# Index-key layout and index-score matmuls of the sparse attention reworked to half-height contractions

A Trainium2 kernel in Tile, reviewed for correctness before it was run.

## The reference

~~~python
import jax, jax.numpy as jnp
from jax import lax
import numpy as np
D_MODEL = 2048
BATCH = 1
SEQ = 256
DEPTH = 2
HEAD_DIM = 128
D_MIX = D_MODEL
N_HEADS_A = 10
N_HEADS_B = 6
N_HEADS_C = 8
N_HEADS_D = 8
IDX_HEADS = 16
IDX_DIM = 64
TOPK_MAX = 256
DILATED = ((128, 1), (512, 4), (2048, 16))
BLOCK = 128
ROPE_THETA = 10000.0
EPS = 1e-6
A_Q = N_HEADS_A * HEAD_DIM
IDX_Q = IDX_HEADS * IDX_DIM
B_W = N_HEADS_B * HEAD_DIM
C_W = N_HEADS_C * HEAD_DIM
D_W = N_HEADS_D * HEAD_DIM
SPLIT0 = (A_Q, HEAD_DIM, HEAD_DIM, IDX_Q, IDX_DIM, IDX_HEADS, B_W, B_W, B_W, D_MIX)
SPLIT1 = (C_W, C_W, C_W, D_W, D_W, D_W, N_HEADS_D, D_MIX)
IN0 = sum(SPLIT0)
IN1 = sum(SPLIT1)
kernel_name = 'hybrid_dsa_dilated_stickbreak_fox'
F32 = jnp.float32
def rmsnorm(x, g):
    xf = x.astype(F32)
    y = xf * lax.rsqrt(jnp.mean(xf * xf, axis=-1, keepdims=True) + EPS)
    return (y * g.astype(F32)).astype(x.dtype)
def rope(t, pos):
    half = t.shape[-1] // 2
    inv = ROPE_THETA ** (-jnp.arange(half, dtype=F32) / half)
    ang = pos.astype(F32)[:, None] * inv[None, :]
    cos = jnp.cos(ang)[None, :, None, :]
    sin = jnp.sin(ang)[None, :, None, :]
    tf = t.astype(F32)
    t1, t2 = tf[..., :half], tf[..., half:]
    return jnp.concatenate([t1 * cos - t2 * sin, t2 * cos + t1 * sin], axis=-1).astype(t.dtype)
def split_cols(t, sizes):
    offs, acc = [], 0
    for s in sizes[:-1]:
        acc += s
        offs.append(acc)
    return jnp.split(t, offs, axis=-1)
def blocks_to_seq(out):
    nb, bsz, q, h, d = out.shape
    return out.transpose(1, 0, 2, 3, 4).reshape(bsz, nb * q, h, d)
def dsa_attention(q, k, v, iq, ik, iw):
    S = q.shape[1]
    topk = min(TOPK_MAX, S // 4)
    key_pos = jnp.arange(S)
    ikf = ik.astype(F32)
    def block(b):
        start = b * BLOCK
        qb = lax.dynamic_slice_in_dim(q, start, BLOCK, axis=1)
        iqb = lax.dynamic_slice_in_dim(iq, start, BLOCK, axis=1).astype(F32)
        iwb = lax.dynamic_slice_in_dim(iw, start, BLOCK, axis=1).astype(F32)
        qpos = start + jnp.arange(BLOCK)
        dots = jnp.einsum('bqhd,bsd->bqhs', iqb, ikf) * (IDX_DIM ** -0.5)
        score = jnp.einsum('bqh,bqhs->bqs', iwb * (IDX_HEADS ** -0.5), jax.nn.relu(dots))
        causal = key_pos[None, :] <= qpos[:, None]
        score = jnp.where(causal[None], score, -jnp.inf)
        _, sel = lax.top_k(score, topk)
        valid = sel <= qpos[None, :, None]
        ks = jax.vmap(lambda kk, ii: kk[ii])(k, sel)
        vs = jax.vmap(lambda vv, ii: vv[ii])(v, sel)
        logits = jnp.einsum('bqhd,bqkd->bqhk', qb, ks).astype(F32) * (HEAD_DIM ** -0.5)
        logits = jnp.where(valid[:, :, None, :], logits, -jnp.inf)
        p = jax.nn.softmax(logits, axis=-1)
        return jnp.einsum('bqhk,bqkd->bqhd', p.astype(v.dtype), vs)
    return blocks_to_seq(lax.map(block, jnp.arange(S // BLOCK)))
def strided_band(q, k, v, dil, steps):
    bsz, S, H, hd = q.shape
    L = S // dil
    nb = -(-L // BLOCK)
    Lp = nb * BLOCK
    def to_blocks(t):
        t = t.reshape(bsz, L, dil, H, hd).transpose(0, 2, 1, 3, 4)
        t = jnp.pad(t, ((0, 0), (0, 0), (0, Lp - L), (0, 0), (0, 0)))
        return t.reshape(bsz, dil, nb, BLOCK, H, hd)
    def with_prev(t):
        prev = jnp.pad(t, ((0, 0), (0, 0), (1, 0), (0, 0), (0, 0), (0, 0)))[:, :, :-1]
        return jnp.concatenate([prev, t], axis=3)
    qb = to_blocks(q)
    kk = with_prev(to_blocks(k))
    vv = with_prev(to_blocks(v))
    logits = jnp.einsum('brnqhd,brnkhd->brnhqk', qb, kk).astype(F32) * (HEAD_DIM ** -0.5)
    qi = jnp.arange(BLOCK)[:, None] + BLOCK
    ki = jnp.arange(2 * BLOCK)[None, :]
    dist = qi - ki
    band = (dist >= 0) & (dist <= steps)
    blk = jnp.arange(nb)[:, None, None]
    valid = band[None] & ((ki[None] >= BLOCK) | (blk > 0))
    logits = jnp.where(valid[None, None, :, None], logits, -jnp.inf)
    m = jnp.max(logits, axis=-1, keepdims=True)
    p = jnp.exp(logits - m)
    l = jnp.sum(p, axis=-1, keepdims=True)
    o = jnp.einsum('brnhqk,brnkhd->brnhqd', p, vv.astype(F32)) / l
    lse = (m + jnp.log(l))[..., 0]
    o = o.transpose(0, 1, 2, 4, 3, 5).reshape(bsz, dil, Lp, H, hd)[:, :, :L]
    o = o.transpose(0, 2, 1, 3, 4).reshape(bsz, S, H, hd)
    lse = lse.transpose(0, 1, 2, 4, 3).reshape(bsz, dil, Lp, H)[:, :, :L]
    lse = lse.transpose(0, 2, 1, 3).reshape(bsz, S, H)
    return o, lse
def dilated_attention(q, k, v):
    outs, lses = [], []
    for window, dil in DILATED:
        o, lse = strided_band(q, k, v, dil, window // dil)
        outs.append(o)
        lses.append(lse)
    alpha = jax.nn.softmax(jnp.stack(lses, axis=0), axis=0)
    o = jnp.einsum('pbsh,pbshd->bshd', alpha, jnp.stack(outs, axis=0))
    return o.astype(q.dtype)
def stick_breaking_attention(q, k, v):
    S = q.shape[1]
    key_pos = jnp.arange(S)
    def block(b):
        start = b * BLOCK
        qb = lax.dynamic_slice_in_dim(q, start, BLOCK, axis=1)
        qpos = start + jnp.arange(BLOCK)
        z = jnp.einsum('bqhd,bshd->bhqs', qb, k).astype(F32) * (HEAD_DIM ** -0.5)
        before = (key_pos[None, :] < qpos[:, None])[None, None]
        log_1m = jnp.where(before, jax.nn.log_sigmoid(-z), 0.0)
        tail = lax.cumsum(log_1m, axis=3, reverse=True) - log_1m
        w = jnp.where(before, jnp.exp(jax.nn.log_sigmoid(z) + tail), 0.0)
        return jnp.einsum('bhqs,bshd->bqhd', w.astype(v.dtype), v)
    return blocks_to_seq(lax.map(block, jnp.arange(S // BLOCK)))
def forgetting_attention(q, k, v, log_f):
    S = q.shape[1]
    key_pos = jnp.arange(S)
    c = jnp.cumsum(log_f.astype(F32), axis=1).transpose(0, 2, 1)
    def block(b):
        start = b * BLOCK
        qb = lax.dynamic_slice_in_dim(q, start, BLOCK, axis=1)
        cb = lax.dynamic_slice_in_dim(c, start, BLOCK, axis=2)
        qpos = start + jnp.arange(BLOCK)
        logits = jnp.einsum('bqhd,bshd->bhqs', qb, k).astype(F32) * (HEAD_DIM ** -0.5)
        logits = logits + (cb[..., :, None] - c[..., None, :])
        causal = (key_pos[None, :] <= qpos[:, None])[None, None]
        p = jax.nn.softmax(jnp.where(causal, logits, -jnp.inf), axis=-1)
        return jnp.einsum('bhqs,bshd->bqhd', p.astype(v.dtype), v)
    return blocks_to_seq(lax.map(block, jnp.arange(S // BLOCK)))
def layer_even(x, norm_g, w_in, w_out):
    bsz, S, _ = x.shape
    pos = jnp.arange(S)
    h = rmsnorm(x, norm_g)
    qa, ka, va, iq, ik, iw, qb, kb, vb, gate = split_cols(h @ w_in, SPLIT0)
    qa = rope(qa.reshape(bsz, S, N_HEADS_A, HEAD_DIM), pos)
    ka = rope(ka.reshape(bsz, S, 1, HEAD_DIM), pos)[:, :, 0]
    iq = rope(iq.reshape(bsz, S, IDX_HEADS, IDX_DIM), pos)
    ik = rope(ik.reshape(bsz, S, 1, IDX_DIM), pos)[:, :, 0]
    o_a = dsa_attention(qa, ka, va, iq, ik, iw)
    qb = rope(qb.reshape(bsz, S, N_HEADS_B, HEAD_DIM), pos)
    kb = rope(kb.reshape(bsz, S, N_HEADS_B, HEAD_DIM), pos)
    vb = vb.reshape(bsz, S, N_HEADS_B, HEAD_DIM)
    o_b = dilated_attention(qb, kb, vb)
    y = jnp.concatenate([o_a.reshape(bsz, S, A_Q), o_b.reshape(bsz, S, B_W)], axis=-1)
    return x + (y * jax.nn.silu(gate)) @ w_out
def layer_odd(x, norm_g, w_in, b_f, w_out):
    bsz, S, _ = x.shape
    h = rmsnorm(x, norm_g)
    qc, kc, vc, qd, kd, vd, fl, gate = split_cols(h @ w_in, SPLIT1)
    shp_c = (bsz, S, N_HEADS_C, HEAD_DIM)
    shp_d = (bsz, S, N_HEADS_D, HEAD_DIM)
    o_c = stick_breaking_attention(qc.reshape(shp_c), kc.reshape(shp_c), vc.reshape(shp_c))
    log_f = jax.nn.log_sigmoid(fl.astype(F32) + b_f.astype(F32))
    o_d = forgetting_attention(qd.reshape(shp_d), kd.reshape(shp_d), vd.reshape(shp_d), log_f)
    y = jnp.concatenate([o_c.reshape(bsz, S, C_W), o_d.reshape(bsz, S, D_W)], axis=-1)
    return x + (y * jax.nn.silu(gate)) @ w_out
def setup_inputs(seed: int = 0) -> dict:
    key = jax.random.key(seed)
    ks = jax.random.split(key, 10)
    nrm = jax.random.normal
    return {
        'x': nrm(ks[0], (BATCH, SEQ, D_MODEL), F32),
        'norm0': 1.0 + 0.02 * nrm(ks[1], (D_MODEL,), F32),
        'w_in0': nrm(ks[2], (D_MODEL, IN0), F32) * D_MODEL ** -0.5,
        'w_out0': nrm(ks[3], (D_MIX, D_MODEL), F32) * D_MIX ** -0.5,
        'norm1': 1.0 + 0.02 * nrm(ks[4], (D_MODEL,), F32),
        'w_in1': nrm(ks[5], (D_MODEL, IN1), F32) * D_MODEL ** -0.5,
        'b_f1': 2.0 + 0.5 * nrm(ks[6], (N_HEADS_D,), F32),
        'w_out1': nrm(ks[7], (D_MIX, D_MODEL), F32) * D_MIX ** -0.5,
        'norm_f': 1.0 + 0.02 * nrm(ks[8], (D_MODEL,), F32),
    }
def reference(x, norm0, w_in0, w_out0, norm1, w_in1, b_f1, w_out1, norm_f):
    for i in range(DEPTH):
        if i % 2 == 0:
            x = layer_even(x, norm0, w_in0, w_out0)
        else:
            x = layer_odd(x, norm1, w_in1, b_f1, w_out1)
    return rmsnorm(x, norm_f)
_drawn_inputs = setup_inputs
def setup_inputs(seed=0):
    import zlib
    import numpy as np
    out = dict(_drawn_inputs(seed))
    spreads = {}
    factors = {'norm0': 3.924, 'norm1': 5.709, 'norm_f': 2.864}
    for name, (base, spread) in spreads.items():
        noise = np.random.default_rng([zlib.crc32(name.encode()), seed]).standard_normal(out[name].shape)
        drawn = base * np.exp(spread * noise) if base else spread * noise
        out[name] = __import__('jax').numpy.asarray(drawn.astype(out[name].dtype))
    for name, factor in factors.items():
        out[name] = (out[name] * factor).astype(out[name].dtype)
    return out
~~~

## The kernel before

This version passed the check below.

~~~python
import numpy as np
import concourse.bass as bass
import concourse.tile as tile
from concourse import mybir
from concourse._compat import with_exitstack
F32 = mybir.dt.float32
BF16 = mybir.dt.bfloat16
F32R = mybir.dt.float32r
AF = mybir.ActivationFunctionType
OP = mybir.AluOpType
PSUM = bass.MemoryType.PSUM
P = 128
NT = 2
SEQ = 256
D = 2048
KT = D // P
HD = 128
HA, HB, HC, HDD = 10, 6, 8, 8
NI, DI = 16, 64
TOPK = 64
EPS = 1e-6
BIG = 1.0e30
O0 = np.cumsum([0, HA * HD, HD, HD, NI * DI, DI, NI, HB * HD, HB * HD, HB * HD]).tolist()
O1 = np.cumsum([0, HC * HD, HC * HD, HC * HD, HDD * HD, HDD * HD, HDD * HD, HDD]).tolist()
ORDER0 = ["B0", "K", "I0", "I1", "B1", "B2", "B3", "A0", "A2", "A4", "A6", "A8", "B4", "B5"]
ORDER1 = ["C0", "F1", "G1"] + [f"C{h}" for h in range(2, HC)] + [f"D{h}" for h in range(HDD)]
YPOS = {}
for _n in ORDER0:
    if _n[0] in "AB":
        for _j in range(2 if _n[0] == "A" else 1):
            YPOS[f"{_n[0]}{int(_n[1]) + _j}"] = len(YPOS)
def _inter(base, dim):
    half = dim // 2
    r = np.empty(dim, np.int64)
    r[0::2] = base + np.arange(half)
    r[1::2] = base + half + np.arange(half)
    return r
def _run_of(base, h):
    return np.arange(base + h * HD, base + (h + 1) * HD)
def _cols0(n):
    qa, ka, va, iq, ik, iw, qb, kb, vb, g = O0
    h = int(n[1:] or 0)
    if n == "K":
        p = [_inter(ka, HD), _run_of(va, 0), _inter(ik, DI), np.arange(iw, iw + NI)]
    elif n[0] == "I":
        p = [_inter(iq + (8 * h + i) * DI, DI) for i in range(8)]
    elif n[0] == "B":
        p = [_inter(qb + h * HD, HD), _inter(kb + h * HD, HD), _run_of(vb, h), _run_of(g, HA + h)]
    else:
        p = [_inter(qa + h * HD, HD), _inter(qa + (h + 1) * HD, HD), _run_of(g, h), _run_of(g, h + 1)]
    return np.concatenate(p)
def _cols1(n):
    qc, kc, vc, qd, kd, vd, fl, g = O1
    h = int(n[1:])
    if n[0] == "F":
        p = [_run_of(qc, h), _run_of(kc, h), np.arange(fl, fl + HDD)]
    elif n[0] == "G":
        p = [_run_of(vc, h), _run_of(g, h)]
    elif n[0] == "C":
        p = [_run_of(qc, h), _run_of(kc, h), _run_of(vc, h), _run_of(g, h)]
    else:
        p = [_run_of(qd, h), _run_of(kd, h), _run_of(vd, h), _run_of(g, HC + h)]
    return np.concatenate(p)
FIRST = (1, 1, 2, 2, 2, 2, 2, 2, 2)
REST = (4, 4, 4, 4)
def _plan(widths, first):
    out, off = [], 0
    for i, w in enumerate(widths):
        pc, kt = [], 0
        for n in (FIRST if (first and i == 0) else REST):
            pc.append((off, kt, n))
            off += P * n * w
            kt += n
        out.append((w, pc))
    return out
def _tile_w(w, cols, plan):
    parts = []
    for c, (_, pc) in zip(cols, plan):
        wc = w[:, c]
        for _, kt, n in pc:
            parts.append(wc[kt * P:(kt + n) * P].reshape(n, P, -1).transpose(1, 0, 2).reshape(-1))
    return np.ascontiguousarray(np.concatenate(parts))
C0 = [_cols0(n) for n in ORDER0]
C1 = [_cols1(n) for n in ORDER1]
CO = [np.arange(i * 512, (i + 1) * 512) for i in range(4)]
PL0 = _plan([len(c) for c in C0], True)
PL1 = _plan([len(c) for c in C1], False)
PLO = _plan([512] * 4, False)
ROWS0 = np.concatenate([_run_of(0, int(n[1]) + (HA if n[0] == "B" else 0)) for n in YPOS])
CW = 1792
RW = 1280
def _consts():
    q = np.arange(P)[:, None]
    k = np.arange(P)[None, :]
    f = np.float32
    tri = (q <= k).astype(f)
    one = np.ones((P, P), f)
    ntri = -(q >= k).astype(f)
    caus = np.where(k <= q, 0.0, BIG).astype(f)
    nmask = np.concatenate([caus, np.zeros((P, P), f), caus], 1)
    def dil(d):
        c = (d >= 0) & (d <= 128)
        c = c.astype(np.int64) + ((d >= 0) & (d % 4 == 0)) + ((d >= 0) & (d % 16 == 0))
        return np.where(c > 0, -np.log(np.maximum(c, 1).astype(np.float64)), BIG).astype(f)
    bmask = np.concatenate([dil(q - k), dil(q + P - np.arange(SEQ)[None, :])], 1)
    sm = np.where(q < k, 0.0, -BIG).astype(f)
    smask = np.concatenate([sm, np.zeros((P, P), f), sm], 1)
    return np.ascontiguousarray(np.concatenate([np.eye(P, dtype=f), tri, one, ntri, -one, nmask, bmask, smask], 1))
def _rope():
    f = np.float32
    pos = np.arange(SEQ).astype(f)
    def tab(dim):
        half = dim // 2
        inv = (f(10000.0) ** (-np.arange(half, dtype=f) / f(half))).astype(f)
        ang = pos[:, None] * inv[None, :]
        c, s = np.cos(ang).astype(f), np.sin(ang).astype(f)
        return np.repeat(c, 2, 1), np.stack([-s, s], -1).reshape(SEQ, dim)
    c, s = tab(HD)
    sc = f(-(HD ** -0.5))
    t = np.concatenate([c * sc, c, s * sc, s], 1).astype(f)
    ci, si = tab(DI)
    t = np.concatenate([t, ci, si], 1)
    return np.ascontiguousarray(t.reshape(NT, P, -1).transpose(1, 0, 2).reshape(P, -1))
PHASE = 512
@with_exitstack
def trunk(ctx, tc, x, xT, g1, w0, wo0, w1, wo1, bf, gf, consts, rope, out):
    nc = tc.nc
    cp = ctx.enter_context(tc.tile_pool(name="cp", bufs=1))
    wp = ctx.enter_context(tc.tile_pool(name="wp", bufs=3))
    hp = ctx.enter_context(tc.tile_pool(name="hp", bufs=2))
    dr = ctx.enter_context(tc.tile_pool(name="dr", bufs=1, space=bass.MemoryType.DRAM))
    pj = ctx.enter_context(tc.tile_pool(name="pj", bufs=2, space=PSUM))
    pa = ctx.enter_context(tc.tile_pool(name="pa", bufs=2, space=PSUM))
    ctx.enter_context(tc.manual_schedule())
    xh, xl = (cp.tile([P, KT, SEQ], F32R, name=n, align_bytes=PHASE) for n in ("xh", "xl"))
    home = [cp.tile([P, KT * SEQ], F32, name=f"w0{n}", tag=n, align_bytes=PHASE) for n in ("yh", "yl")]
    ys = []
    cons = cp.tile([P, CW], F32, name="cons")
    rt = cp.tile([P, NT, RW // 2], F32, name="rt")
    xs = cp.tile([P, NT, D], F32, name="xs")
    x0 = hp.tile([P, KT + SEQ], F32, name="x0", tag="u2", bufs=1)
    g0 = x0[:, 0:KT]
    gn1 = cp.tile([P, KT], F32, name="gn1")
    bfs = cp.tile([P, HDD], F32, name="bfs")
    ident = cons[:, 0:128]
    tri1 = cons[:, 128:384]
    tri = cons[:, 128:256]
    ones = cons[:, 256:384]
    ntri = cons[:, 384:512]
    nones = cons[:, 512:640]
    nmask = cons[:, 640:1024]
    bmask = cons[:, 1024:1408]
    smask = cons[:, 1408:1792]
    ss = cp.tile([P, 3, NT, 5], F32, name="ss")
    rstd = cp.tile([P, 3, NT], F32, name="rstd")
    mhalf = cp.tile([P, NT], F32, name="mhalf")
    nc.vector.memset(ss, 0.0)
    ssp = cp.tile([P, 1], F32, name="ssp")
    hr0 = cp.tile([P, NT], F32, name="hr0")
    rr = cp.tile([P, 2, NT], F32, name="rr")
    nr1 = cp.tile([P, NT], F32, name="nr1")
    vA = hp.tile([P, NT, P], F32, name="vA", tag="vt", bufs=1)
    kA = hp.tile([P, P], F32, name="kA", tag="kA", bufs=1)
    kAh = hp.tile([P, SEQ], F32R, name="kAh", tag="kAh", bufs=1)
    kAl = hp.tile([P, SEQ], F32R, name="kAl", tag="kAl", bufs=1)
    ikh = hp.tile([P, 2, SEQ], F32R, name="ikh", tag="ikh", bufs=1)
    ikl = hp.tile([P, 2, SEQ], F32R, name="ikl", tag="ikl", bufs=1)
    iw = cp.tile([P, NT, NI], F32, name="iw")
    score = cp.tile([P, 384], F32, name="score")
    nbA = score
    logf = cp.tile([P, NT, HDD], F32, name="logf")
    cq = cp.tile([P, NT, HDD], F32, name="cq")
    cT = score[0:HDD, 0:SEQ]
    cp.tile([P, 88], F32, name="fill")
    cTd = dr.tile([HDD, SEQ], F32, name="cTd")
    r0, r1, r2 = rstd[:, 0, :], rstd[:, 1, :], rstd[:, 2, :]
    BLK = ((0, slice(0, P)), (1, slice(P, 384)))
    jobs = [(w0, PL0[i], n, 0) for i, n in enumerate(ORDER0)]
    jobs += [(wo0, PLO[i], f"P{i}", 1) for i in range(4)]
    jobs += [(w1, PL1[i], n, 0) for i, n in enumerate(ORDER1)]
    jobs += [(wo1, PLO[i], f"Q{i}", 1) for i in range(4)]
    pieces, halves = [], []
    for ji, (wd, (w, pc), _, _) in enumerate(jobs):
        for off, kt0, n in pc:
            for j0 in range(0, n, 2):
                halves.append((ji, len(pieces), kt0 + j0, j0, min(2, n - j0)))
            pieces.append((wd, off, n, w))
    raws, parts = {}, {}
    st = {"load": 0, "split": 0}
    def load():
        i = st["load"]
        if i == len(pieces):
            return
        st["load"] += 1
        wd, off, n, w = pieces[i]
        if i < len(FIRST):
            kt = sum(FIRST[:i])
            load_xT(kt)
            raws[i] = home[kt // 8][:, (kt % 8) * w:(kt % 8 + n) * w]
        else:
            raws[i] = wp.tile([P, n * w], F32, name="raw", tag="raw")
        q = nc.scalar if i == 0 else nc.sync
        q.dma_start(raws[i], wd[off:off + P * n * w].rearrange("(p f) -> p f", p=P))
        if i == len(FIRST):
            nc.sync.dma_start(rt.rearrange("p a b -> p (a b)"), rope)
            for th in range(NT):
                nc.sync.dma_start(xs[:, th, :], x[th * P:(th + 1) * P, :])
        if i == len(FIRST) + 1:
            nc.sync.dma_start(cons, consts)
    def split(upto):
        while st["split"] < min(upto, len(halves)):
            i = st["split"]
            st["split"] += 1
            ji, pi, kt, j0, m = halves[i]
            w = pieces[pi][3]
            if jobs[ji][2] == "Q3" and kt < 8:
                hi = xh.rearrange("p a b -> p (a b)")[:, kt * w:(kt + m) * w]
                lo = xl.rearrange("p a b -> p (a b)")[:, kt * w:(kt + m) * w]
            else:
                hi = wp.tile([P, m * w], F32R, name="whi", tag="whi", bufs=4)
                lo = wp.tile([P, m * w], F32R, name="wlo", tag="wlo", bufs=4)
            if ji == 0:
                feed0(kt, m)
            rw = raws[pi][:, j0 * w:(j0 + m) * w]
            nc.scalar.activation(hi, rw, AF.Copy)
            nc.vector.tensor_tensor(lo, rw, hi.bitcast(F32), op=OP.subtract)
            parts[i] = (hi, lo)
            if (i + 1 == len(halves) or halves[i + 1][1] != pi) and (pi >= len(FIRST) - 1 or kt + m == 10):
                load()
    side = []
    clock = {"t": 0.0}
    def start(g):
        n = next(g, None)
        if n is not None:
            side.append([g, n])
    def advance(by):
        for e in list(side):
            e[1] -= by
            if e[1] <= 0:
                try:
                    e[1] = next(e[0])
                except StopIteration:
                    side.remove(e)
    def tick(w):
        clock["t"] += w / 512
        if clock["t"] >= 0.99:
            clock["t"] -= 1.0
            advance(1)
    AHEAD = 3
    hidx = [0]
    def product(o, a, b, wh, wl, kt):
        nc.tensor.matmul(o, a, wh, start=(kt == 0), stop=False)
        nc.tensor.matmul(o, a, wl, start=False, stop=False)
        nc.tensor.matmul(o, b, wh, start=False, stop=(kt == KT - 1))
    def project(ji):
        _, (w, _), name, which = jobs[ji]
        ah, al = ys if which else (xh, xl)
        ps = [pj.tile([P, 512], F32, name=f"pj{th}", tag=f"pj{th}") for th in range(NT)]
        mine = [i for i in range(hidx[0], len(halves)) if halves[i][0] == ji]
        hidx[0] = mine[-1] + 1
        def kts(i, ths, cs=slice(0, w)):
            _, _, kt0, _, m = halves[i]
            hi, lo = parts[i]
            for j in range(m):
                kt = kt0 + j
                for th in ths:
                    t = slice(th * P, (th + 1) * P)
                    product(ps[th][:, cs], ah[:, kt, t], al[:, kt, t], hi[:, j * w:(j + 1) * w][:, cs],
                            lo[:, j * w:(j + 1) * w][:, cs], kt)
                tick(w * len(ths) / 2)
        if name == "Q3":
            for i in mine:
                split(i + 1 + AHEAD)
                kts(i, (0,))
            finish(ps, 0)
            for c2 in range(2):
                if c2:
                    ps[1] = pj.tile([P, 512], F32, name="pj1", tag="pj1")
                for i in mine:
                    kts(i, (1,), slice(c2 * 256, (c2 + 1) * 256))
                tail(ps, c2)
            finish(ps, 1)
            return ps
        for i in mine:
            split(i + 1 + AHEAD)
            kts(i, (0, 1))
        return ps
    def rotate(dst, src, cos, sin, r, m):
        n = r * m
        t1 = hp.tile([P, 512], F32, name="rot1", tag="rt1")
        t2 = hp.tile([P, 512], F32, name="rot2", tag="rt2")
        pair = lambda a: a.rearrange("p (r m two) -> p r m two", r=r, two=2)
        wide = lambda a: a.rearrange("p (r m) -> p r m", r=r)
        cb = cos.unsqueeze(1).to_broadcast([P, r, m]) if r > 1 else wide(cos)
        sb = sin.rearrange("p (m two) -> p m two", two=2).unsqueeze(1)
        sb = sb.to_broadcast([P, r, m // 2, 2]) if r > 1 else pair(sin)
        nc.vector.tensor_tensor(wide(t1[:, 0:n]), wide(src), cb, op=OP.mult)
        nc.vector.tensor_tensor(pair(t2[:, 0:n]), pair(src)[:, :, :, ::-1], sb, op=OP.mult)
        nc.gpsimd.tensor_tensor(dst, t1[:, 0:n], t2[:, 0:n], op=OP.add)
    def turn(srcs):
        pt = pa.tile([P, 512], F32, name="tp", tag="tp", bufs=2)
        for i, s in enumerate(srcs):
            nc.tensor.transpose(pt[:, i * P:(i + 1) * P], s, ident)
        return pt
    def qk_turned(srcs):
        pt = turn(srcs)
        f = hp.tile([P, 256], F32, name="qkf", tag="qkf", bufs=1)
        hi = hp.tile([P, 384], F32R, name="qkh", tag="qkh", bufs=1)
        lo = hp.tile([P, 384], F32R, name="qkl", tag="qkl", bufs=1)
        nc.scalar.activation(hi, pt[:, P:512], AF.Copy)
        nc.scalar.activation(f, pt[:, 0:256], AF.Copy)
        nc.vector.tensor_tensor(lo, pt[:, P:512], hi.bitcast(F32), op=OP.subtract)
        return f, hi, lo
    def three(o, ah, al, bh, bl):
        nc.tensor.matmul(o, ah, bh, start=True, stop=False)
        nc.tensor.matmul(o, ah, bl, start=False, stop=False)
        nc.tensor.matmul(o, al, bh, start=False, stop=True)
    def qk_of(t):
        f, hi, lo = t
        return f[:, 0:P], f[:, P:256], hi[:, 256:384], lo[:, 256:384], hi[:, 0:256], lo[:, 0:256]
    def weigh_out(pT, vs, u, sc, kt):
        po = pa.tile([P, SEQ], F32, name="o", tag="o", bufs=1)
        nc.tensor.matmul(po[:, 0:P], pT[0], vs[0], start=True, stop=True)
        nc.tensor.matmul(po[:, P:SEQ], pT[1], vs[0], start=True, stop=False)
        nc.tensor.matmul(po[:, P:SEQ], pT[2], vs[1], start=False, stop=True)
        y = hp.tile([P, SEQ], F32, name="y", tag="y", bufs=2)
        for th in range(NT):
            t = slice(th * P, (th + 1) * P)
            nc.vector.scalar_tensor_tensor(y[:, t], po[:, t], sc[:, th:th + 1], u[:, t], op0=OP.mult, op1=OP.mult)
        yield 2 if kt == KT - 1 else 3
        pt = turn([y[:, 0:P], y[:, P:SEQ]])
        yh, yl = ys
        nc.scalar.activation(yh[:, kt, :], pt[:, 0:SEQ], AF.Copy)
        nc.vector.tensor_tensor(yl[:, kt, :], pt[:, 0:SEQ], yh[:, kt, :].bitcast(F32), op=OP.subtract)
    def softmax_head(qk, nb, vs, u, rs, kt):
        q0, k0, q1h, q1l, kh, kl = qk
        pS = pa.tile([P, 384], F32, name="s", tag="s", bufs=1)
        nc.tensor.matmul(pS[:, 0:P], q0, k0, start=True, stop=True)
        three(pS[:, P:384], q1h, q1l, kh, kl)
        sn = hp.tile([P, 384], F32, name="sn", tag="sn", bufs=2)
        nm = hp.tile([P, NT], F32, name="nm", tag="nm", bufs=2)
        pr = hp.tile([P, 384], F32, name="pr", tag="pr", bufs=2)
        l = hp.tile([P, NT], F32, name="l", tag="l", bufs=2)
        for th, s in BLK:
            nc.vector.tensor_tensor_reduce(sn[:, s], pS[:, s], nb[:, s], op0=OP.add, op1=OP.min, scale=1.0,
                                           scalar=3.0e38, accum_out=nm[:, th:th + 1])
            nc.scalar.activation(pr[:, s], sn[:, s], AF.Exp, scale=-1.0, bias=nm[:, th:th + 1],
                                 accum_out=l[:, th:th + 1])
        yield 3
        pt = turn([pr[:, 0:P], pr[:, P:SEQ], pr[:, SEQ:384]])
        pT = hp.tile([P, 384], F32, name="pT", tag="pT", bufs=2)
        nc.scalar.activation(pT, pt[:, 0:384], AF.Copy)
        sc = hp.tile([P, NT], F32, name="sc", tag="sc", bufs=2)
        nc.vector.reciprocal(sc, l)
        nc.vector.tensor_tensor(sc, sc, rs, op=OP.mult)
        yield 2
        yield from weigh_out([pT[:, i * P:(i + 1) * P] for i in range(3)], vs, u, sc, kt)
    def sumsq(i, th, c):
        j = hp.tile([P, 512], F32, name="sq", tag="rt1")
        nc.scalar.activation(j, xs[:, th, c * 512:(c + 1) * 512], AF.Square, accum_out=ss[:, i, th, c:c + 1])
    def norm(i, ths=slice(0, NT)):
        r = rstd[:, i, ths]
        nc.vector.tensor_reduce(r, ss[:, i, ths, :], axis=mybir.AxisListType.X, op=OP.add)
        nc.vector.tensor_scalar(r, r, 1.0 / D, EPS, op0=OP.mult, op1=OP.add)
        nc.gpsimd.tensor_tensor(r, r, mhalf[:, ths], op=OP.pow)
    xst = {}
    def load_xT(kt):
        if kt == 0:
            nc.sync.dma_start(x0, xT[:, 0:KT + SEQ])
            return
        n = 1 if kt == 1 else 2
        if kt == 1:
            for c, k0 in enumerate((1, 9)):
                t = wp.tile([P, 8, SEQ], F32, name="xst", tag="raw")
                for j in range(min(8, KT - k0)):
                    xst[k0 + j] = t[:, j, :]
                xst["ab"[c]] = t
        for k in range(kt, kt + n):
            if k == kt or k == 9:
                m = min(kt + n, 9 if k < 9 else KT) - k
                t, j = (xst["a"], k - 1) if k < 9 else (xst["b"], k - 9)
                nc.sync.dma_start(t[:, j:j + m, :].rearrange("p a b -> p (a b)"),
                                  xT[:, KT + k * SEQ:KT + (k + m) * SEQ])
    def feed0(kt, m):
        for k in range(kt, kt + m):
            a = xst[k] if k else x0[:, KT:]
            if k == 0:
                nc.vector.tensor_scalar(xh[:, k, :], a, g0[:, k:k + 1], None, op0=OP.mult)
            else:
                nc.scalar.activation(xh[:, k, :], a, AF.Copy, scale=g0[:, k:k + 1])
            nc.vector.scalar_tensor_tensor(xl[:, k, :], a, g0[:, k:k + 1], xh[:, k, :].bitcast(F32),
                                           op0=OP.mult, op1=OP.subtract)
    def norm0():
        for th in range(NT):
            for c in range(4):
                sumsq(0, th, c)
                if c % 2:
                    yield 1
        norm(0)
        for th in range(NT):
            nc.vector.tensor_scalar(rt[:, th, :], rt[:, th, :], r0[:, th:th + 1], None, op0=OP.mult)
        nc.vector.tensor_scalar(hr0, r0, 0.5, None, op0=OP.mult)
    def head_b(ps, h):
        qk = hp.tile([P, 512], F32, name="qk", tag="qk")
        v = hp.tile([P, NT, P], F32, name="v", tag="v")
        u = hp.tile([P, SEQ], F32, name="u", tag="u")
        tg = hp.tile([P, SEQ], F32, name="tg", tag="tg")
        for th in range(NT):
            t = slice(th * P, (th + 1) * P)
            rotate(qk[:, th * 256:(th + 1) * 256], ps[th][:, 0:256], rt[:, th, 0:256], rt[:, th, 256:512], 1, 256)
            nc.scalar.activation(tg[:, t], ps[th][:, 384:512], AF.Tanh, scale=hr0[:, th:th + 1])
            nc.scalar.activation(v[:, th], ps[th][:, 256:384], AF.Copy, scale=r0[:, th:th + 1])
        for th in range(NT):
            t = slice(th * P, (th + 1) * P)
            nc.vector.scalar_tensor_tensor(u[:, t], tg[:, t], 1.0, ps[th][:, 384:512], op0=OP.add, op1=OP.mult)
        yield 4
        t = qk_turned([qk[:, 0:P], qk[:, P:256], qk[:, 384:512], qk[:, 256:384]])
        yield 2
        yield from softmax_head(qk_of(t), bmask, [v[:, 0], v[:, 1]], u, hr0, YPOS[f"B{h}"])
    def keys_a(ps):
        kr = hp.tile([P, 512], F32, name="kr", tag="qk")
        for th in range(NT):
            rotate(kr[:, th * P:(th + 1) * P], ps[th][:, 0:P], rt[:, th, P:2 * P], rt[:, th, 3 * P:4 * P], 1, P)
            o = 256 + th * P
            rotate(kr[:, o:o + DI], ps[th][:, 256:320], rt[:, th, 512:576], rt[:, th, 576:640], 1, DI)
            nc.gpsimd.tensor_copy(kr[:, o + DI:o + P], kr[:, o:o + DI])
            nc.scalar.activation(vA[:, th, :], ps[th][:, P:2 * P], AF.Copy, scale=r0[:, th:th + 1])
            nc.vector.tensor_scalar(iw[:, th, :], ps[th][:, 320:336], r0[:, th:th + 1], None, op0=OP.mult)
        yield 4
        pt = turn([kr[:, i * P:(i + 1) * P] for i in range(4)])
        nc.scalar.activation(kA, pt[:, 0:P], AF.Copy)
        nc.scalar.activation(kAh, pt[:, 0:256], AF.Copy)
        nc.vector.tensor_tensor(kAl, pt[:, 0:256], kAh.bitcast(F32), op=OP.subtract)
        for j in range(2):
            d = slice(j * DI, (j + 1) * DI)
            nc.scalar.activation(ikh[d, j], pt[d, 256:512], AF.Copy)
            nc.vector.tensor_tensor(ikl[d, j], pt[d, 256:512], ikh[d, j].bitcast(F32), op=OP.subtract)
    def index(ps, c):
        qr = [hp.tile([P, 512], F32, name="iqr", tag="qk") for _ in range(NT)]
        ih = hp.tile([P, NT, 512], F32R, name="ih", tag="ih", bufs=1)
        il = hp.tile([P, NT, 512], F32R, name="il", tag="il", bufs=1)
        for th in range(NT):
            rotate(qr[th], ps[th], rt[:, th, 512:576], rt[:, th, 576:640], 8, DI)
        yield 3
        for th in range(NT):
            pt = turn([qr[th][:, i * P:(i + 1) * P] for i in range(4)])
            nc.scalar.activation(ih[:, th], pt, AF.Copy)
            nc.vector.tensor_tensor(il[:, th], pt, ih[:, th].bitcast(F32), op=OP.subtract)
            yield 2
        for h2 in range(4):
            for th, s in BLK:
                n = P * (th + 1)
                pS = pa.tile([P, 512], F32, name="s", tag="s", bufs=1)
                o = pS[:, 0:2 * n].rearrange("p (a b) -> p a b", a=2)
                a = slice(h2 * P, (h2 + 1) * P)
                nc.tensor.matmul(o, ih[:, th, a], ikh[:, :, 0:n], start=True, stop=False)
                nc.tensor.matmul(o, ih[:, th, a], ikl[:, :, 0:n], start=False, stop=False)
                nc.tensor.matmul(o, il[:, th, a], ikh[:, :, 0:n], start=False, stop=True)
                rl = hp.tile([P, 512], F32, name="rl", tag="rl")
                nc.scalar.activation(rl[:, 0:2 * n], pS[:, 0:2 * n], AF.Relu, scale=DI ** -0.5 * NI ** -0.5)
                for j in range(2):
                    h = 8 * c + 2 * h2 + j
                    first = h == 0
                    nc.vector.scalar_tensor_tensor(score[:, s], rl[:, j * n:(j + 1) * n], iw[:, th, h:h + 1],
                                                   nmask[:, s] if first else score[:, s],
                                                   op0=OP.mult, op1=OP.subtract if first else OP.add)
                yield 1
    def best():
        for r in range(TOPK // 8):
            for th, s in BLK:
                m8 = hp.tile([P, 8], F32, name="m8", tag="m8")
                nc.vector.max(m8, score[:, s])
                nc.vector.match_replace(score[:, s], m8, score[:, s], -3.0e38)
                yield 2
        nc.vector.tensor_scalar(nbA, score, -2.0e38, BIG, op0=OP.is_gt, op1=OP.mult)
        nc.vector.tensor_tensor(nbA, nbA, nmask, op=OP.max)
    def both(a, b):
        yield from a
        yield from b
    def heads_a(ps, h):
        qk = hp.tile([P, 512], F32, name="qk", tag="qk")
        u = hp.tile([P, 2, NT, P], F32, name="u2", tag="u2", bufs=1)
        for th in range(NT):
            rotate(qk[:, th * 256:(th + 1) * 256], ps[th][:, 0:256], rt[:, th, 0:P], rt[:, th, 256:384], 2, P)
            tg = hp.tile([P, 256], F32, name="tg", tag="tg")
            nc.scalar.activation(tg, ps[th][:, 256:512], AF.Tanh, scale=hr0[:, th:th + 1])
            nc.vector.scalar_tensor_tensor(u[:, :, th, :], tg.rearrange("p (a b) -> p a b", a=2), 1.0,
                                           ps[th][:, 256:512].rearrange("p (a b) -> p a b", a=2),
                                           op0=OP.add, op1=OP.mult)
        yield 4
        pt = turn([qk[:, 0:P], qk[:, P:256], qk[:, 256:384], qk[:, 384:512]])
        f = hp.tile([P, 256], F32, name="qqf", tag="qkf", bufs=1)
        hi = hp.tile([P, 256], F32R, name="qqh", tag="qkh", bufs=1)
        lo = hp.tile([P, 256], F32R, name="qql", tag="qkl", bufs=1)
        nc.scalar.activation(hi, pt[:, 256:512], AF.Copy)
        nc.scalar.activation(f, pt[:, 0:256], AF.Copy)
        nc.vector.tensor_tensor(lo, pt[:, 256:512], hi.bitcast(F32), op=OP.subtract)
        yield 2
        js = [slice(j * P, (j + 1) * P) for j in range(2)]
        hs = [softmax_head((f[:, js[j]], kA, hi[:, js[j]], lo[:, js[j]], kAh, kAl), nbA, [vA[:, 0], vA[:, 1]],
                           u[:, j].rearrange("p a b -> p (a b)"), hr0, YPOS[f"A{h + j}"]) for j in range(2)]
        start(delay(hs[1], 2))
        yield from hs[0]
    def delay(g, n):
        yield n
        yield from g
    def residual(ps, i, c, ths=(0, 1)):
        for th in ths:
            s = xs[:, th, c * 512:(c + 1) * 512]
            nc.vector.tensor_tensor(s, ps[th], s, op=OP.add)
            sumsq(i, th, c)
            if i == 2 and c < 3:
                nc.gpsimd.tensor_tensor(s, s, gb[c // 2][:, (c % 2) * 512:(c % 2 + 1) * 512], op=OP.mult)
    def feed1(ps, c):
        residual(ps, 1, c)
        yield 2
        for k2 in range(c * 4, c * 4 + 4, 2):
            pt = pa.tile([P, 2, SEQ], F32, name="tp", tag="tp", bufs=2)
            for j in range(2):
                for th in range(NT):
                    nc.tensor.transpose(pt[:, j, th * P:(th + 1) * P], xs[:, th, (k2 + j) * P:(k2 + j + 1) * P], ident)
            for j in range(2):
                kt = k2 + j
                gs = gn1[:, kt:kt + 1]
                nc.scalar.activation(xh[:, kt, :], pt[:, j, :], AF.Copy, scale=gs)
                nc.vector.scalar_tensor_tensor(xl[:, kt, :], pt[:, j, :], gs, xh[:, kt, :].bitcast(F32),
                                               op0=OP.mult, op1=OP.subtract)
            yield 1
        if c == 3:
            norm(1)
            nc.vector.tensor_scalar(rr[:, 0], r1, HD ** -0.5, None, op0=OP.mult)
            nc.vector.tensor_scalar(rr[:, 1], r1, -(HD ** -0.5), None, op0=OP.mult)
            nc.vector.tensor_scalar(nr1, r1, -1.0, None, op0=OP.mult)
    def scaled_qk(ps, sgn):
        qk = hp.tile([P, 512], F32, name="qk", tag="qk")
        for th in range(NT):
            nc.scalar.activation(qk[:, th * 256:th * 256 + P], ps[th][:, 0:P], AF.Copy, scale=rr[:, sgn, th:th + 1])
            nc.vector.tensor_scalar(qk[:, th * 256 + P:(th + 1) * 256], ps[th][:, P:256], r1[:, th:th + 1], None,
                                    op0=OP.mult)
        return qk
    def vg1(ps, o):
        v = hp.tile([P, NT, P], F32, name="v", tag="v")
        u = hp.tile([P, SEQ], F32, name="u", tag="u")
        e = hp.tile([P, SEQ], F32, name="e", tag="tg")
        for th in range(NT):
            t = slice(th * P, (th + 1) * P)
            nc.scalar.activation(e[:, t], ps[th][:, o + P:o + 256], AF.Exp, scale=nr1[:, th:th + 1])
            nc.scalar.activation(v[:, th], ps[th][:, o:o + P], AF.Copy, scale=r1[:, th:th + 1])
        nc.vector.tensor_scalar(e, e, 1.0, 3.0e38, op0=OP.add, op1=OP.min)
        nc.vector.reciprocal(e, e)
        for th in range(NT):
            t = slice(th * P, (th + 1) * P)
            nc.vector.tensor_tensor(u[:, t], ps[th][:, o + P:o + 256], e[:, t], op=OP.mult)
        return v, u
    def forget(ps):
        z = hp.tile([P, NT, HDD], F32, name="fz", tag="fz", bufs=1)
        e = hp.tile([P, NT, HDD], F32, name="fe", tag="fe", bufs=1)
        flat = lambda t: t.rearrange("p a b -> p (a b)")
        for th in range(NT):
            nc.vector.scalar_tensor_tensor(z[:, th], ps[th][:, 256:264], r1[:, th:th + 1], bfs,
                                           op0=OP.mult, op1=OP.add)
        nc.scalar.activation(e, z, AF.Abs)
        nc.scalar.activation(e, e, AF.Exp, scale=-1.0)
        nc.scalar.activation(e, e, AF.Ln, bias=1.0)
        nc.vector.scalar_tensor_tensor(flat(logf), flat(z), 0.0, flat(e), op0=OP.min, op1=OP.subtract)
        yield 5
        pc = pa.tile([P, 512], F32, name="s", tag="s", bufs=1)
        nc.tensor.matmul(pc[:, 0:HDD], tri, logf[:, 0], start=True, stop=True)
        nc.tensor.matmul(pc[:, HDD:2 * HDD], ones, logf[:, 0], start=True, stop=False)
        nc.tensor.matmul(pc[:, HDD:2 * HDD], tri, logf[:, 1], start=False, stop=True)
        nc.tensor.matmul(pc[0:HDD, 256:512], logf[:, 0], tri1, start=True, stop=False)
        nc.tensor.matmul(pc[0:HDD, 384:512], logf[:, 1], tri, start=False, stop=True)
        nc.vector.tensor_copy(flat(cq), pc[:, 0:2 * HDD])
        nc.vector.tensor_copy(cT, pc[0:HDD, 256:512])
        nc.gpsimd.dma_start(cTd, cT)
    def forget_bias(h):
        cb = hp.tile([P, SEQ], F32, name="cb", tag="rl")
        nc.gpsimd.dma_start(cb, cTd[h:h + 1, :].to_broadcast([P, SEQ]))
        nb = hp.tile([P, 384], F32, name="nb", tag=("ikh", "ikl")[h % 2], bufs=1)
        yield 6
        nc.vector.scalar_tensor_tensor(nb[:, 0:P], cb[:, 0:P], cq[:, 0, h:h + 1], nmask[:, 0:P],
                                       op0=OP.subtract, op1=OP.add)
        nc.vector.scalar_tensor_tensor(nb[:, P:384], cb, cq[:, 1, h:h + 1], nmask[:, P:384],
                                       op0=OP.subtract, op1=OP.add)
        biases[h] = nb
    biases = {}
    def stick_head(qk, v, u, kt):
        k1, q1, k0h, k0l, qh, ql = qk
        pZ = pa.tile([P, 384], F32, name="s", tag="s", bufs=1)
        nc.tensor.matmul(pZ[:, 0:P], k1, q1, start=True, stop=True)
        three(pZ[:, P:384], k0h, k0l, qh, ql)
        z = hp.tile([P, 384], F32, name="z", tag="sn")
        nc.vector.tensor_tensor(z, pZ, smask, op=OP.add)
        sp = hp.tile([P, 384], F32, name="sp", tag="pr")
        nc.scalar.activation(sp, z, AF.Abs)
        nc.scalar.activation(sp, sp, AF.Exp, scale=-1.0)
        nc.scalar.activation(sp, sp, AF.Ln, bias=1.0)
        nc.vector.scalar_tensor_tensor(sp, z, 0.0, sp, op0=OP.max, op1=OP.add)
        hi, lo = sph[:, P:512], spl[:, P:512]
        nc.scalar.activation(hi, sp, AF.Copy)
        nc.vector.tensor_tensor(lo, sp, hi.bitcast(F32), op=OP.subtract)
        yield 5
        pW = pa.tile([P, 384], F32, name="s", tag="s", bufs=1)
        nc.tensor.matmul(pW, tris[0], hi, start=True, stop=False)
        nc.tensor.matmul(pW, tris[0], lo, start=False, stop=False)
        nc.tensor.matmul(pW[:, 0:256], tris[1], sph[:, 0:256], start=False, stop=False)
        nc.tensor.matmul(pW[:, 0:256], tris[1], spl[:, 0:256], start=False, stop=True)
        w = hp.tile([P, 384], F32, name="wT", tag="pT")
        nc.vector.tensor_tensor(w, pW, z, op=OP.add)
        nc.scalar.activation(w, w, AF.Exp)
        yield 3
        yield from weigh_out([w[:, 256:384], w[:, P:256], w[:, 0:P]], [v[:, 0], v[:, 1]], u, r1, kt)
    def head_c(ps, h):
        qk = scaled_qk(ps, 0)
        v, u = vg1(ps, 256)
        yield 2
        t = qk_turned([qk[:, 384:512], qk[:, 256:384], qk[:, 0:P], qk[:, P:256]])
        yield 2
        yield from stick_head(qk_of(t), v, u, h)
    def head_cf(ps, qk):
        v, u = vg1(ps, 0)
        yield 2
        t = qk_turned([qk[:, 384:512], qk[:, 256:384], qk[:, 0:P], qk[:, P:256]])
        yield 2
        yield from stick_head(qk_of(t), v, u, 1)
    def head_d(ps, h):
        qk = scaled_qk(ps, 1)
        v, u = vg1(ps, 256)
        yield 2
        t = qk_turned([qk[:, 0:P], qk[:, P:256], qk[:, 384:512], qk[:, 256:384]])
        yield 2
        yield from softmax_head(qk_of(t), biases[h], [v[:, 0], v[:, 1]], u, r1, HC + h)
    def tail(ps, c2):
        s = xs[:, 1, 1536 + c2 * 256:1536 + (c2 + 1) * 256]
        nc.vector.tensor_tensor(s, ps[1][:, c2 * 256:(c2 + 1) * 256], s, op=OP.add)
        j = hp.tile([P, 512], F32, name="sq", tag="rt1")
        nc.vector.tensor_tensor_reduce(j[:, 0:256], s, s, op0=OP.mult, op1=OP.add, scale=1.0, scalar=0.0,
                                       accum_out=ss[:, 2, 1, 3 + c2:4 + c2])
        if c2 == 0:
            nc.vector.tensor_reduce(ssp, ss[:, 2, 1, 0:4], axis=mybir.AxisListType.X, op=OP.add)
            nc.vector.tensor_scalar(ssp, ssp, 1.0 / D, EPS, op0=OP.mult, op1=OP.add)
    def finish(ps, th):
        if th == 0:
            residual(ps, 2, 3, (th,))
            norm(2, slice(0, 1))
        else:
            nc.vector.tensor_scalar(r2[:, 1:2], ss[:, 2, 1, 4:5], 1.0 / D, ssp, op0=OP.mult, op1=OP.add)
            nc.gpsimd.tensor_tensor(r2[:, 1:2], r2[:, 1:2], mhalf[:, 0:1], op=OP.pow)
        r = r2[:, th:th + 1]
        blk = lambda c: xs[:, th, c * 512:(c + 1) * 512]
        dst = lambda c: out[th * P:(th + 1) * P, c * 512:(c + 1) * 512]
        nc.vector.tensor_scalar(blk(0), blk(0), r, None, op0=OP.mult)
        nc.sync.dma_start(dst(0), blk(0))
        nc.scalar.activation(blk(1), blk(1), AF.Copy, scale=r)
        nc.scalar.dma_start(dst(1), blk(1))
        nc.vector.scalar_tensor_tensor(blk(3), blk(3), r, gb[1][:, 512:1024], op0=OP.mult, op1=OP.mult)
        nc.sync.dma_start(dst(3), blk(3))
        nc.scalar.activation(blk(2), blk(2), AF.Copy, scale=r)
        nc.sync.dma_start(dst(2), blk(2))
    warm = hp.tile([P, 512], BF16, name="warm", tag="u")
    nc.vector.memset(warm, 0.0)
    pw = pa.tile([P, 512], F32, name="s", tag="s", bufs=1)
    for _ in range(8):
        nc.tensor.matmul(pw, warm[:, 0:P], warm, start=True, stop=True)
    nc.vector.memset(mhalf, -0.5)
    nc.scalar.activation(hr0, mhalf, AF.Copy)
    for _ in range(len(FIRST) + 1):
        load()
    split(2)
    gb, held = [], None
    for ji, (_, _, name, _) in enumerate(jobs):
        ps = project(ji)
        k, h = name[0], int(name[1:] or 0)
        if name == "B0":
            ys += [cp.tile([P, KT, SEQ], F32R, name=n, tag=n, align_bytes=PHASE) for n in ("yh", "yl")]
            nc.gpsimd.memset(ikh.bitcast(F32), 0.0)
            nc.gpsimd.memset(ikl.bitcast(F32), 0.0)
        if name == "I1":
            nc.gpsimd.dma_start(gn1, g1)
            nc.gpsimd.dma_start(bfs, bf)
        if name == "P0":
            sph = hp.tile([P, 512], F32R, name="sph", tag="ih", bufs=1)
            spl = hp.tile([P, 512], F32R, name="spl", tag="il", bufs=1)
            for t in (sph, spl):
                nc.gpsimd.memset(t[:, 0:P].bitcast(F32), 0.0)
            tt = hp.tile([P, 2, P], F32R, name="tris", tag="vt", bufs=1)
            nc.scalar.preload_act_table_set("natural_log_exp_and_others")
            tris = [tt[:, 0], tt[:, 1]]
            nc.scalar.activation(tris[0], ntri, AF.Copy)
            nc.scalar.activation(tris[1], nones, AF.Copy)
        if name == "D1":
            for c in range(2):
                gb.append(hp.tile([P, 1024], F32, name="gb", tag=("ih", "il")[c], bufs=1))
                nc.gpsimd.dma_start(gb[c], gf[:, c * 1024:(c + 1) * 1024])
        if name == "B0":
            start(both(norm0(), head_b(ps, 0)))
        elif k == "B":
            start(head_b(ps, h))
        elif k == "K":
            start(keys_a(ps))
        elif k == "I":
            start(both(index(ps, h), best()) if h else index(ps, h))
        elif k == "A":
            start(heads_a(ps, h))
        elif k == "P":
            start(feed1(ps, h))
        elif k == "F":
            held = scaled_qk(ps, 0)
            start(forget(ps))
        elif k == "G":
            start(head_cf(ps, held))
        elif k == "C":
            start(head_c(ps, h))
        elif k == "D":
            start(head_d(ps, h))
        elif k == "Q" and h < 3:
            residual(ps, 2, h)
        if name == "C7" or (k == "D" and h < HDD - 1):
            start(delay(forget_bias(h + 1 if k == "D" else 0), 1))
def kernel(x, norm0, w_in0, w_out0, norm1, w_in1, b_f1, w_out1, norm_f):
    import concourse.bacc as _bacc
    from concourse.bass_utils import run_bass_kernel_spmd as _run
    a = lambda t: np.ascontiguousarray(np.asarray(t))
    w0, wo0, w1, wo1 = (np.asarray(t) for t in (w_in0, w_out0, w_in1, w_out1))
    ins = [
        ("x", a(x).reshape(SEQ, D)),
        ("xT", np.concatenate([np.asarray(norm0).reshape(KT, P).T,
                               a(x).reshape(SEQ, KT, P).transpose(2, 1, 0).reshape(P, KT * SEQ)], axis=1)),
        ("norm1", a(np.asarray(norm1).reshape(KT, P).T)),
        ("w_in0", _tile_w(w0, C0, PL0)),
        ("w_out0", _tile_w(wo0[ROWS0], CO, PLO)),
        ("w_in1", _tile_w(w1, C1, PL1)),
        ("w_out1", _tile_w(wo1, CO, PLO)),
        ("b_f1", a(np.broadcast_to(np.asarray(b_f1)[None, :], (P, HDD)))),
        ("norm_f", a(np.broadcast_to(np.asarray(norm_f)[None, :], (P, D)))),
        ("consts", _consts()),
        ("rope", _rope()),
    ]
    nc = _bacc.Bacc("TRN2", target_bir_lowering=False, num_devices=1)
    arrays, aps = {}, []
    for name, v in ins:
        arrays[f"in_{name}_dram"] = v
        aps.append(nc.dram_tensor(f"in_{name}_dram", v.shape, mybir.dt.from_np(v.dtype), kind="ExternalInput").ap())
    aps.append(nc.dram_tensor("out_0_dram", (SEQ, D), F32, kind="ExternalOutput").ap())
    with tile.TileContext(nc) as tc:
        trunk(tc, *aps)
    r = _run(nc, [arrays], core_ids=[0])
    return r.results[0]["out_0_dram"].reshape(1, SEQ, D)
~~~

## The change

The index keys were stored as a zero-padded block-diagonal pair, so one full-height matmul scored two heads and half of its multiplications were by zero. The change stores the transposed keys once per 64-partition half and drops the padding and its two memsets. It then runs one 64-row matmul per head on the matching half of the stationary and moving operands. Each head keeps the three-term high/low product in its own columns of the score tile, so results should stay the same with less memory and less setup.

~~~diff
--- before.py
+++ after.py
@@ -162,10 +162,10 @@
     vA = hp.tile([P, NT, P], F32, name="vA", tag="vt", bufs=1)
     kA = hp.tile([P, P], F32, name="kA", tag="kA", bufs=1)
     kAh = hp.tile([P, SEQ], F32R, name="kAh", tag="kAh", bufs=1)
     kAl = hp.tile([P, SEQ], F32R, name="kAl", tag="kAl", bufs=1)
-    ikh = hp.tile([P, 2, SEQ], F32R, name="ikh", tag="ikh", bufs=1)
-    ikl = hp.tile([P, 2, SEQ], F32R, name="ikl", tag="ikl", bufs=1)
+    ikh = hp.tile([P, SEQ], F32R, name="ikh", tag="ikh", bufs=1)
+    ikl = hp.tile([P, SEQ], F32R, name="ikl", tag="ikl", bufs=1)
     iw = cp.tile([P, NT, NI], F32, name="iw")
     score = cp.tile([P, 384], F32, name="score")
     nbA = score
     logf = cp.tile([P, NT, HDD], F32, name="logf")
@@ -430,12 +430,10 @@
         pt = turn([kr[:, i * P:(i + 1) * P] for i in range(4)])
         nc.scalar.activation(kA, pt[:, 0:P], AF.Copy)
         nc.scalar.activation(kAh, pt[:, 0:256], AF.Copy)
         nc.vector.tensor_tensor(kAl, pt[:, 0:256], kAh.bitcast(F32), op=OP.subtract)
-        for j in range(2):
-            d = slice(j * DI, (j + 1) * DI)
-            nc.scalar.activation(ikh[d, j], pt[d, 256:512], AF.Copy)
-            nc.vector.tensor_tensor(ikl[d, j], pt[d, 256:512], ikh[d, j].bitcast(F32), op=OP.subtract)
+        nc.scalar.activation(ikh, pt[:, 256:512], AF.Copy)
+        nc.vector.tensor_tensor(ikl, pt[:, 256:512], ikh.bitcast(F32), op=OP.subtract)
     def index(ps, c):
         qr = [hp.tile([P, 512], F32, name="iqr", tag="qk") for _ in range(NT)]
         ih = hp.tile([P, NT, 512], F32R, name="ih", tag="ih", bufs=1)
         il = hp.tile([P, NT, 512], F32R, name="il", tag="il", bufs=1)
@@ -450,13 +448,13 @@
         for h2 in range(4):
             for th, s in BLK:
                 n = P * (th + 1)
                 pS = pa.tile([P, 512], F32, name="s", tag="s", bufs=1)
-                o = pS[:, 0:2 * n].rearrange("p (a b) -> p a b", a=2)
                 a = slice(h2 * P, (h2 + 1) * P)
-                nc.tensor.matmul(o, ih[:, th, a], ikh[:, :, 0:n], start=True, stop=False)
-                nc.tensor.matmul(o, ih[:, th, a], ikl[:, :, 0:n], start=False, stop=False)
-                nc.tensor.matmul(o, il[:, th, a], ikh[:, :, 0:n], start=False, stop=True)
+                for i, (x, y) in enumerate(((ih, ikh), (ih, ikl), (il, ikh))):
+                    for j in range(2):
+                        d = slice(j * DI, (j + 1) * DI)
+                        nc.tensor.matmul(pS[:, j * n:(j + 1) * n], x[d, th, a], y[d, 0:n], start=(i == 0), stop=(i == 2))
                 rl = hp.tile([P, 512], F32, name="rl", tag="rl")
                 nc.scalar.activation(rl[:, 0:2 * n], pS[:, 0:2 * n], AF.Relu, scale=DI ** -0.5 * NI ** -0.5)
                 for j in range(2):
                     h = 8 * c + 2 * h2 + j
@@ -672,10 +670,8 @@
         ps = project(ji)
         k, h = name[0], int(name[1:] or 0)
         if name == "B0":
             ys += [cp.tile([P, KT, SEQ], F32R, name=n, tag=n, align_bytes=PHASE) for n in ("yh", "yl")]
-            nc.gpsimd.memset(ikh.bitcast(F32), 0.0)
-            nc.gpsimd.memset(ikl.bitcast(F32), 0.0)
         if name == "I1":
             nc.gpsimd.dma_start(gn1, g1)
             nc.gpsimd.dma_start(bfs, bf)
         if name == "P0":
~~~

## The check

The check is the build for the chip, then a run in the instruction-level simulator with its race detector on. The run must end, and the outputs must be finite and agree with the reference within bounds. The ways it can end:

A. it passes
B. a data race: two accesses to the same memory (SBUF, PSUM or DRAM) that nothing orders, a PSUM bank conflict among them
C. a semaphore race: a wait that different increments can meet, or an increment or clear that is not ordered with a wait and can change what the wait sees
D. deadlock or hang: instructions wait on each other for ever, whether the build finds the cycle, the simulator stops, or the run times out
E. NaN or inf turns up in an output or on the way
F. wrong values: finite, but they differ from the reference by more than the check allows
G. a read of memory that was never written or still holds another tile's data, or an access out of bounds
H. the build refuses the kernel: no space, an operand or instruction that the hardware rules do not allow, or a check of the builder such as low-precision accumulation
I. the chip stops the program with an error

## The review, before the run

**PSUM accumulation in `index` (least trusted place).** `pS` is `[P, 512]` F32, which is exactly one 2 KiB bank. The old code ran one accumulation group across both heads' columns. The new loop has the product `i` outside and the head `j` inside, with `start=(i == 0), stop=(i == 2)`.

For `th = 1`, `n = 256`, program order on the tensor engine is:
1. `i=0, j=0`: columns 0:256, start. Writes `ih·ikh` for the even head and sets those bits.
2. `i=0, j=1`: columns 256:512, start. Writes the odd head.
3. `i=1, j=0`: columns 0:256, no start.
4. `i=1, j=1`: columns 256:512, no start.
5. `i=2, j=0` and `i=2, j=1`: no start.

The Trainium skill's PSUM page says that a first-matmul flag clears the written bits of the whole 2 KiB bank in every quadrant the output touches, not only of its own columns. Both outputs cover all 128 partitions. Step 2 therefore clears the bits of columns 0:256 while the even head's group is still open.

Step 3 finds those bits clear and overwrites `ih·ikh` with `ih·ikl`. Step 5 then adds `il·ikh`. The even head keeps only its two residual terms and loses the dominant one. The odd head is correct, because no start follows its own. For `th = 0`, `n = 128`, the columns are 0:128 and 128:256 of the same bank, with the same outcome.

**Effect on the output.** This happens for all four `h2`, both `c` and both `th`, so heads 0, 2, …, 14 (8 of 16) contribute almost nothing to `score`. The causal mask still enters through `nmask` at `h == 0`, and everything stays finite. `best()` then picks the top 64 keys from a score built on half the heads.

Rows with at most 64 causal keys are unaffected. Later rows select different keys. `norm0` is scaled by 3.924, so logits are large and the softmax is peaked. Losing a strong key therefore changes a row of `o_a` outright, and ten of the sixteen heads in layer 0 use this selection. The error is far beyond rounding.

**Row tiles.** The `j=0` and `j=1` matmuls sit on partitions 0:64 and 64:128, two row tiles writing the same bank back to back. The skill's PSUM page also warns that different row tiles must not write one bank and quadrant at the same time. A detector that models this could report a bank conflict first. All of these matmuls are on one in-order engine, so value corruption seems the likelier first report.

**Key layout: safe.** `keys_a` copies `kr[:, o:o + DI]` into `kr[:, o + DI:o + P]`. After the transpose, `pt[:, 256:512]` holds the same keys in rows 0:64 and 64:128. `ikh` and `ikl` are thus right in both halves.

**Query layout: safe.** Each transposed 128-column block of `qr` holds head `2*h2` in rows 0:64 and `2*h2+1` in rows 64:128. `x[d, th, a]` pairs correctly with `y[d, 0:n]`, and both operands start on the same partition.

**Removed memsets: safe.** Both tiles are now written in full, all 128 partitions and 256 columns, before any read. `index` for `I0` starts only after a further 16-tick projection, as before.

**Slots: safe.** Tags `ikh` and `ikl` are later used by `nb` with 384 columns. The slot takes the larger size, so the footprint shrinks from 512 to 384 columns. The order of first writes is unchanged.

**Reader of `pS`: safe.** The Relu reads `pS[:, 0:2 * n]`, all of it written. The single-slot `s` tag orders reuse as before.

**Names: safe.** `x`, `y` and `i` are local to `index`. `load` still sees the kernel argument `x`.

**Other multi-matmul banks: safe.** `weigh_out` and `forget` finish one group before starting the next. In `stick_head`, `pW` starts once over all 384 columns.

Chances: A 4%, B 11%, C 1%, D 1%, E 1%, F 74%, G 1%, H 5%, I 2%.

Forecast: F.

## The result

The version failed with a data race.

~~~text
PsumBankConflict: PSUM bank conflict (core 0): PE WRITE(s_822) and the earlier PE WRITE(s_822) both use PSUM bank 4, partitions 0-31, and nothing orders them: the earlier instruction is PE instruction #375 and engine PE is only synchronized with PE instructions through #346. PSUM collision: two Tensor Engine matmuls from different row tiles (stationary operands at SBUF partitions 0 and 64, tiling mode 64x128) write the same PSUM bank quadrant (partitions 0-127 and 0-127) without ordering. The PE array runs different row tiles of one tiling mode concurrently; on trn2 this is NRT error 1004 (PSUM_COLLISION) at 4 or more fp32 columns per matmul and silently wrong sums at 1-2 columns. Order the two with a semaphore wait, or put them on different banks. (neuron-cc's scheduler fences such pairs, in a pass concourse does not run; Tile serializes the accesses to each PSUM bank.)
Prior Instruction I-823 :  PE Matmult wait:S[Activation_49]>=70 out=[dt.float32@s_822_set:[[512, 128], [1, 128]]] in=[dt.float32r@ikh_96_set:[[256, 64], [1, 128]], dt.float32r@ih_732_set:[[1024, 64], [1, 128]]] start_tensor_calc=True stop_tensor_calc=False tile_size=(64, 128) tile_position=(0, 0) 
Current Instruction I-824 :  PE Matmult out=[dt.float32@s_822_set+128:[[512, 128], [1, 128]]] in=[dt.float32r@ikh_96_set+16384:[[256, 64], [1, 128]], dt.float32r@ih_732_set+65536:[[1024, 64], [1, 128]]] start_tensor_calc=True stop_tensor_calc=False tile_size=(64, 128) tile_position=(64, 0) 
~~~

## The repair

A later version passed the same check. Against the failing version:

~~~diff
--- before.py
+++ after.py
@@ -448,14 +448,15 @@
         for h2 in range(4):
             for th, s in BLK:
                 n = P * (th + 1)
-                pS = pa.tile([P, 512], F32, name="s", tag="s", bufs=1)
+                pS = [pa.tile([P, SEQ], F32, name="s2", tag=g, bufs=1) for g in ("s", "o")]
                 a = slice(h2 * P, (h2 + 1) * P)
                 for i, (x, y) in enumerate(((ih, ikh), (ih, ikl), (il, ikh))):
                     for j in range(2):
                         d = slice(j * DI, (j + 1) * DI)
-                        nc.tensor.matmul(pS[:, j * n:(j + 1) * n], x[d, th, a], y[d, 0:n], start=(i == 0), stop=(i == 2))
+                        nc.tensor.matmul(pS[j][:, 0:n], x[d, th, a], y[d, 0:n], start=(i == 0), stop=(i == 2))
                 rl = hp.tile([P, 512], F32, name="rl", tag="rl")
-                nc.scalar.activation(rl[:, 0:2 * n], pS[:, 0:2 * n], AF.Relu, scale=DI ** -0.5 * NI ** -0.5)
+                for j in range(2):
+                    nc.scalar.activation(rl[:, j * n:(j + 1) * n], pS[j][:, 0:n], AF.Relu, scale=DI ** -0.5 * NI ** -0.5)
                 for j in range(2):
                     h = 8 * c + 2 * h2 + j
                     first = h == 0
~~~

## Which parts matter

Each of these was run through the same check:

- only the part of the repair at lines 456 to 458 (from `nc.tensor.matmul(pS[:, j * n:(j + 1) * n], x[d, th, a], y[d, 0:n], sta`) of the failing version: was refused by the build ("IndexError: too many indices for AP: access pattern is 1-dimensional, but 2 were indexed /   line 270, in kts: tick(w * len(ths) / 2) /   line 248, in tick: advance(1)")

## Why

**The fault.** It lies in the inner loop of `index`:

`d = slice(j * DI, (j + 1) * DI)`
`nc.tensor.matmul(pS[:, j * n:(j + 1) * n], x[d, th, a], y[d, 0:n], start=(i == 0), stop=(i == 2))`

With `DI = 64`, `d` is 0:64 for `j = 0` and 64:128 for `j = 1`. The stationary operands therefore start at SBUF partitions 0 and 64, which places the two matmuls in two different row tiles of the array. The message prints them as `tile_position=(0, 0)` and `tile_position=(64, 0)`, both with `tile_size=(64, 128)`.

Both write `pS`, a single `[P, 512]` F32 tile. That is 2 KiB per partition, exactly one bank. The stationary slice has 128 columns, so each matmul writes all 128 partitions and therefore every quadrant. Disjoint columns do not separate them, because the conflict is counted per bank and quadrant.

**Locating the pair.**
- Both instructions carry `start_tensor_calc=True`, so `i = 0`.
- Both outputs are 128 columns wide, the second at `+128`, so `n = 128` and `th = 0`.
- The first stationary operand has no offset and the second has 65536 = 64 × 1024, so `h2 = 0`.

They are thus the `j = 0` and `j = 1` matmuls of the first product of such a trip. The second prints no wait. The tool says PE is synchronized with PE instructions only through #346, while the earlier matmul is #375. Order of issue on one engine is not accepted as ordering between row tiles, since the array may run them concurrently.

The old code had no such pair. Its matmuls contracted all 128 partitions against the zero-padded `ikh` and `ikl`, so only one row tile was in use.

**The repair.** `pS = [pa.tile([P, SEQ], F32, name="s2", tag=g, bufs=1) for g in ("s", "o")]` gives each head its own tile. The two tags are separate slots and a PSUM tile is padded to a bank, so the tiles are in two banks. `pS[j][:, 0:n]` then ties each row tile to one bank within a trip. This is a cure: the two row tiles no longer share a bank.

It also removes a second fault that the review worked out. In the failing order, the `j = 1` start comes while head `j = 0` still has its group open in the same bank. After the repair only one group is open per bank. No run above shows the wrong values themselves.

The tag `o` was the natural place. `pj0` and `pj1` with two buffers take four banks, `tp` takes two, `s` one and `o` one, which makes all eight.

**Which lines matter.** The changed matmul and Relu lines alone were refused with `IndexError: too many indices for AP`. There `pS` is still one tile, so `pS[j]` drops a dimension and `[:, 0:n]` has one index too many. That run shows those lines depend on the allocation line, and it says nothing about the race. The split Relu follows from having two tiles and does not itself remove a conflict.

**Not settled.** Putting `j` outside `i` would close one head's group before the next starts, but it would leave two row tiles adjacent on one bank. Nor was a semaphore wait between the row tiles in one bank tried. Both are not run. The cost of sharing `o` with `weigh_out` was not measured.

## On a chip

Yes, it would do harm. The Trainium skill's page "PSUM — Partial Sum Buffer" reports that two TensorE writes from different row tiles of one tiling mode into one bank and quadrant raise error 1004 at four or more fp32 columns per matmul, and the tool message agrees; these matmuls write 128 or 256 columns. By the same page, the second start would also clear the first head's written bits, so the scores of even heads would be wrong even without a collision.

## The review in hindsight

The review named the cause but chose another letter. Under "Row tiles" it said that `j=0` and `j=1` are "two row tiles writing the same bank back to back" and recalled the rule against it. It then set this aside: "All of these matmuls are on one in-order engine, so value corruption seems the likelier first report."

That step assumed that issue order on the tensor engine orders writes from different row tiles. The rule it had just cited exists because row tiles run concurrently, so it already answered the question. The code showed the rest: `d` alternates between partitions 0 and 64 in the innermost loop, both halves write one 2 KiB `pS`, and nothing stands between them.

The review did say that a detector "could report a bank conflict first", which was right, but its ranking gave that little weight. The check runs with a race detector on, and a conflict between two matmuls can be reported at the second one. Values are compared with the reference only when the output is finished.

The `has_written` analysis agrees with the PSUM rules, and the repair removes that hazard too, but no run above showed the wrong values. The checks of key layout, query layout and removed memsets fit the repair, which leaves those lines alone.

## What to carry to other kernels

When a full-height matmul is split into partial-height ones, list the start partition of each stationary operand and the PSUM bank it writes. Different row tiles of one tiling mode must not write one bank quadrant unordered: put them on different banks or order the two, for instance with a semaphore wait; disjoint columns of one bank and program order on the tensor engine do not separate them. In the same change, check that no `start=True` falls in a bank and quadrant where another group is still open. When two faults are present, ask which one the check can see first: a race between two instructions can be reported before any comparison of outputs.
